# A change to a kernel

A Trainium2 kernel in raw Bass. Each change is traced through the code before it is run; then its result is given, and at the end why.

## The inputs

From the reference program:

~~~python
D_MODEL = 1024
BATCH = 1
SEQ = 512
DEPTH = 2
N_EVEN = (DEPTH + 1) // 2
N_ODD = DEPTH // 2
D_PLE = 256
EPS = 1e-6
CONV_GROUPS = 8
CONV_GROUP_DIM = 64
CONV_DIM = CONV_GROUPS * CONV_GROUP_DIM
CONV_WIDTH = 3
GMLP_HEADS = 8
GMLP_HEAD_DIM = 64
GMLP_DIM = GMLP_HEADS * GMLP_HEAD_DIM
GMLP_CHUNK = 128
EVEN_IN = 3 * CONV_DIM + 2 * GMLP_DIM
EVEN_MIX = CONV_DIM + GMLP_DIM
MLA_HEADS = 8
MLA_NOPE = 64
MLA_ROPE = 32
MLA_V = 64
MLA_QK = MLA_NOPE + MLA_ROPE
Q_LORA = 384
KV_LORA = 256
ROPE_THETA = 10000.0
ATTN_BLOCK = 128
MLSTM_HEADS = 4
MLSTM_QK = 64
MLSTM_V = 128
MLSTM_CHUNK = 64
ODD_IN = Q_LORA + KV_LORA + MLA_ROPE + 2 * MLSTM_HEADS * MLSTM_QK + 2 * MLSTM_HEADS * MLSTM_V + 2 * MLSTM_HEADS
ODD_MIX = MLA_HEADS * MLA_V + MLSTM_HEADS * MLSTM_V
D_FF = -(-8 * D_MODEL // (3 * 256)) * 256
DEPTH_2 = 1
GLA_HEADS = 4
GLA_DK_HEAD = 64
GLA_DV_HEAD = 128
GLA_DK = GLA_HEADS * GLA_DK_HEAD
GLA_DV = GLA_HEADS * GLA_DV_HEAD
GLA_GATE_RANK = 16
GLA_GATE_TAU = 16.0
def setup_inputs(seed=0):
    out = dict(first_inputs(seed))
    for name, value in second_inputs(seed + 1).items():
        if name != "x":
            out[name + "_2"] = value
    return out
def setup_inputs(seed=0):
    import zlib
    import numpy as np
    out = dict(_drawn_inputs(seed))
    spreads = {}
    factors = {'g_ple': 3.712,
     'ev_g_v': 3.423,
     'od_g_qa': 8.0,
     'od_g_kva': 7.628,
     'od_g_q': 8.0,
     'od_g_k': 8.0,
     'od_g_mh': 17.177,
     'gla_b_gate_2': 4.566,
     'gla_norm_2': 29.222,
     'swa_sinks_2': 64.0,
     'ffn_conv_b_2': 24.192,
     'norm_mix_pre_2': 3.241,
     'norm_mix_post_2': 6.798,
     'norm_ffn_pre_2': 4.791,
     'norm_ffn_post_2': 7.002,
     'gla_w_gate_up_2': 2.787,
     'pool_scale_2': 8.0,
     'w_branch_swa_2': 3.461}
    for name, (base, spread) in spreads.items():
        noise = np.random.default_rng([zlib.crc32(name.encode()), seed]).standard_normal(out[name].shape)
        drawn = base * np.exp(spread * noise) if base else spread * noise
        out[name] = __import__('jax').numpy.asarray(drawn.astype(out[name].dtype))
    for name, factor in factors.items():
        out[name] = (out[name] * factor).astype(out[name].dtype)
    return out
~~~

## The kernel

This version passes the check below. Parts that the changes do not touch are left out, as marked.

~~~python
from contextlib import ExitStack
import concourse.bass as bass
from concourse import mybir
F32 = mybir.dt.float32
F32R = mybir.dt.float32r
I32 = mybir.dt.int32
U32 = mybir.dt.uint32
ALU = mybir.AluOpType
ACT = mybir.ActivationFunctionType
AX_X = mybir.AxisListType.X
P = 128
T = 512
NT = T // P
D = 1024
DC = D // P
# ... lines 16 to 18 left out
FC = FF // P
SLOTS = 2
SLOT = 12 * P
BANKS = 4
# ... lines 23 to 56 left out
COLS = {}
# ... lines 58 to 73 left out
    base = {}
    for name, units, outs, works in STAGES:
        base[name] = (u, g, m)
# ... lines 77 to 80 left out
        self.banks, self.full, self.done = banks, full, done
    def bank(self, n):
        return self.banks[n % BANKS]
    def wait_full(self, eng, n, more=0):
        eng.wait_ge(self.full[n % BANKS], more + n // BANKS + 1)
    def wait_done(self, eng, n, more=0):
        eng.wait_ge(self.done[n % BANKS], more + n // BANKS + 1)
    def wait_free(self, eng, n, more=0):
        if n >= BANKS:
            eng.wait_ge(self.done[n % BANKS], more + n // BANKS)
# ... lines 91 to 93 left out
    def did(self, ins):
        ins.then_inc(self.sem, 1)
        self.n = self.n + 1
    def settle(self):
        self.eng.wait_ge(self.sem, self.n)
# ... lines 99 to 114 left out
def on(name):
    return any(s[0] == name for s in STAGES)
def ffn_units(up, down):
    return [("out", up, i) for i in range(2 * FC)] + [(("half", "out")[i % 2], down, i) for i in range(2 * DC)]
def fm(array, n, at=0):
    return [("out", array, at + i) for i in range(n)]
def tm(array, at=0):
# ... lines 122 to 175 left out
def build(nc, a, out):
    base, n_units = stage_bases()
    with ExitStack() as ctx:
        def sb(name, shape, dt=F32):
            return ctx.enter_context(nc.sbuf_tensor("s_" + name, shape, dt))
# ... lines 181 to 186 left out
        split_ring = sb("split_ring", [P, SLOTS, 2, SLOT], F32R)
        arena_at = nc.sbuf_base
        arena = sb("arena", [P, 2 * DC * T + 2 * FC * T])
        tmp = sb("tmp", [P, 4, T])
# ... lines 191 to 199 left out
        ms = sb("ms", [P, 64])
        ln_ms = sb("ln_ms", [P, 64])
# ... lines 202 to 208 stand in the diff
            for s in shape:
                n *= s
            v = arena[:, at:at + n]
            if len(shape) == 2:
                v = v.rearrange("p (a b) -> p a b", a=shape[0])
            if len(shape) == 3:
                v = v.rearrange("p (a b c) -> p a b c", a=shape[0], b=shape[1])
            return v, at + n
        def halves_of(name, at, n):
            v = nc.alloc_sbuf_tensor_at("s_" + name, [P, 2, n, T], F32R, offset=arena_at + 4 * at)
            return v[:], at + 2 * n * T
        hn, A = halves_of("hn", 0, DC)
        act, _ = halves_of("act", A, FC)
        y, Y_END = halves_of("y", A, DC)
        sq_hn, at = region(0, DC, T)
        o_buf, _ = region(at, DC, T)
        sq_rest, _ = region(A, DC, T)
        p_raw, at = region(Y_END + 4096, 2, T)
        p_in, _ = halves_of("p_in", at, 2)
        ws, at = region(Y_END, 8, P)
        z_pad, at = region(at, 2, 2 + T)
        conv, at = region(at, 2, T)
        u_g, at = region(at, 4, T)
        v_t, at = region(at, NT, 512)
        v_sq, at = region(at, 2, 512)
        b_row = arena[0:1, at:at + 8 * P].rearrange("p (a b) -> p a b", a=8)
        lat, LAT_END = halves_of("lat", Y_END, 5)
        mq, at = region(LAT_END, 2, T)
        mk, at = region(at, 2, T)
        mv, at = region(at, NT, 512)
        mo, at = region(at, NT, 512)
        lat_sq, _ = region(at, 5, T)
        rdiag, at = region(0, MLSTM_BLOCKS, P)
        dec, at = region(at, 2, T)
        sT, at = region(at, 2, T)
        hv, at = region(at, NT, 512)
        hv_sq, at = region(at, NT, 512)
        assert at <= A
        kv_t, at = region(0, NT, 1024)
        qk_sq, _ = region(at, 2, 1024)
        turn_tmp, _ = region(at, 4, T)
        probT, at = region(at, 4, T)
        probT2, at = region(at, 4, T)
        q_t, at = region(LAT_END, NT, 768)
        k_t, at = region(at, NT, 768)
        qT, at = region(at, 2, T)
        kT, at = region(at, 2, T)
        prob, at = region(at, 2, T)
        branch = []
        at = A
# ... lines 259 to 261 left out
        BRANCH_END = at
        gq, at = region(A, 2, T)
        gk, at = region(at, 2, T)
        cum, at = region(at, 2, T)
        kd, at = region(at, 2, T)
        gv, at = region(at, NT, 512)
        gr, at = region(at, NT, 512)
        pair, at = region(at, 2, 2, T)
        near, at = region(at, NT, 512)
        far, at = region(at, GLA_HEADS, 768)
        qd, at = region(at, 2, T)
        go, at = region(at, NT, 512)
# ... lines 274 to 285 stand in the diff
        g_low = tmp[0:16, 3, :]
        w_low = sb("w_low", [P, DC, 16])
        w_gate_up = sb("w_gate_up", [16, 256])
# ... lines 289 to 295 left out
        SW = {k: base["swa"][2] + i for i, k in enumerate(swa_order())} if on("swa") else {}
# ... lines 297 to 317 left out
        def col(name, c=0, n=1):
            return cols[:, COLS[name] + c:COLS[name] + c + n]
        def row(name, at, n):
            return rows[:, ROWS[name] + at:ROWS[name] + at + n]
        stream = Turns([ctx.enter_context(nc.psum_tensor(f"stream_bank{i}", [P, 512], F32)) for i in range(BANKS)],
                       sems("stream_full", BANKS), sems("stream_done", BANKS))
        work = Turns([ctx.enter_context(nc.psum_tensor(f"work_bank{i}", [P, 512], F32)) for i in range(BANKS)],
                     sems("work_full", BANKS), sems("work_done", BANKS))
        slot_loaded = sems("slot_loaded", SLOTS)
# ... lines 327 to 374 left out
        pad_ready = sem("pad_ready")
# ... lines 376 to 380 left out
        split_ready = sems("split_ready", SLOTS)
# ... lines 382 to 407 left out
        for name, units, _, _ in STAGES:
# ... lines 409 to 422 left out
        def wait_unit(eng, u, more=0):
            eng.wait_ge(split_ready[u % SLOTS], more + u // SLOTS + 1)
# ... lines 425 to 437 left out
        def _(sp):
# ... lines 439 to 441 left out
            for name, units, _, _ in STAGES:
                u0 = base[name][0]
                u = u0
                while u < u0 + units:
                    array, i = weights[u]
                    n = a[array].shape[2]
                    if u - u0 == SLOTS and FFN_UNITS == units:
                        with sp.Fori(1, 2 * FC // SLOTS) as r:
                            for j in range(SLOTS):
                                sp.wait_ge(split_ready[(u + j) % SLOTS], r + (u0 + j) // SLOTS)
                                sp.dma_start(ring[:, (u + j) % SLOTS, 0:n].unsqueeze(1),
                                             a[array][bass.ds(SLOTS * r + j, 1)].rearrange("a p n -> p a n")).then_inc(
# ... lines 454 to 456 left out
                    if u >= SLOTS:
                        sp.wait_ge(split_ready[u % SLOTS], u // SLOTS)
                    sp.dma_start(ring[:, u % SLOTS, 0:n], a[array][i]).then_inc(slot_loaded[u % SLOTS], 16)
# ... lines 460 to 466 left out
        def _(pool):
            def split(u, n, r=0, more=None, free=None):
                s = u % SLOTS
                pool.wait_ge(slot_loaded[s], 16 * (r + u // SLOTS + 1))
# ... lines 471 to 474 left out
                pool.wait_ge(w_high, (u if more is None else more) + 1)
                nc.gpsimd.tensor_tensor(split_ring[:, s, 1, 0:n], ring[:, s, 0:n], hi.bitcast(F32), ALU.subtract).then_inc(
                    split_ready[s], 1)
            def split_stage(name, skip=0):
                u0, g, _ = base[name]
# ... lines 480 to 537 left out
        def _(pe):
# ... lines 539 to 554 left out
            def product(o, w, x, start, stop):
                nc.tensor.matmul(o, w(0), x(0), start=start, stop=False)
                nc.tensor.matmul(o, w(0), x(1), start=False, stop=False)
                return nc.tensor.matmul(o, w(1), x(0), start=False, stop=stop)
            def feature_out(u, g, x, k_tiles, at=0, more_u=0, more_g=0, wait_x=None, signal=True, start=True, stop=True, k0=0):
                wait_unit(pe, u, more_u)
                for k in range(k_tiles):
                    if wait_x is not None:
                        wait_x(k)
                    mm = product(stream.bank(g)[:], lambda p: split_ring[:, u % SLOTS, p, at + k * P:at + (k + 1) * P],
                                 lambda p: x(k0 + k, p), start and k == 0, stop and k == k_tiles - 1)
                return mm
            def hn_in(k, p):
# ... lines 568 to 570 left out
            def token_outs(u, g, x, per_unit):
                for t in range(NT):
                    stream.wait_free(pe, g + t)
                for i in range(4):
                    wait_unit(pe, u + i)
                    for k in range(2):
                        for t in range(NT):
                            mm = product(stream.bank(g + t)[:], lambda p: x(2 * i + k, p)[:, t * P:(t + 1) * P],
                                         lambda p: split_ring[:, (u + i) % SLOTS, p, k * 512:(k + 1) * 512],
                                         i == 0 and k == 0, i == 3 and k == 1)
                            if i == 3 and k == 1:
                                mm.then_inc(stream.full[(g + t) % BANKS], 1)
                    if i < 3:
# ... lines 584 to 606 stand in the diff
                simple_outs(u, g, 16, hn_in, hn_wait("norm_mix0"))
                token_outs(u + 16, g + 16, hn_in, 2)
# ... lines 609 to 619 left out
                            mm = nc.tensor.matmul(o, ones[0:1, 0:64], b_row[0:1, head, :], start=False, stop=True)
                    mm.then_inc(work.full[(m + hp) % BANKS], 1)
# ... lines 622 to 635 stand in the diff
                def down(i, first):
                    for j in range(4):
                        pe.wait_ge(stream.done[(g2 + j) % BANKS], i + (g2 + j) // BANKS)
                        for half in range(2):
                            ux = u + 2 * j + half
                            wait_unit(pe, ux, 8 // SLOTS * i)
                            for k in range(11):
                                if first and j == 0:
                                    act_wait(11 * half + k)
                                mm = product(stream.bank(g2 + j)[:], lambda p: split_ring[:, ux % SLOTS, p, k * P:(k + 1) * P],
                                             lambda p: act[:, p, 11 * half + k, :], half == 0 and k == 0, half == 1 and k == 10)
                            mm.then_inc(stream.full[(g2 + j) % BANKS] if half else down_half, 1)
                down(0, True)
                down(1, False)
# ... lines 650 to 660 stand in the diff
                    for k in range(2):
                        mm = product(stream.bank(g + 2 * c + 1)[:],
                                     lambda p: split_ring[:, (u + c) % SLOTS, p, (8 + k) * P:(9 + k) * P],
                                     lambda p: p_in[:, p, k, :], k == 0, k == 1)
                    mm.then_inc(stream.full[(g + 2 * c + 1) % BANKS], 1)
            def odd_in():
                u, g, m = base["odd_in"]
                simple_outs(u, g, 9, hn_in, hn_wait("norm_mix1"))
                token_outs(u + 9, g + 9, hn_in, 2)
                token_outs(u + 13, g + 13, hn_in, 2)
# ... lines 671 to 745 left out
            def mla_up():
                u, g, _ = base["mla_up"]
# ... lines 748 to 802 left out
            def odd_out():
                u, g, _ = base["odd_out"]
# ... lines 805 to 828 left out
            def gla():
# ... lines 830 to 832 left out
                for n in range(LEVELS):
                    if n:
                        pe.wait_ge(pair_ready, n)
                    for q in range(NT):
                        m, r = GW["level", n, q], 64 * (q % 2)
                        work.wait_free(pe, m)
                        for o in range(4):
                            i, c = 2 * (q // 2) + o // 2, o % 2
                            cut = (slice(r, r + 64), c, slice(i * P, (i + 1) * P))
# ... lines 842 to 847 stand in the diff
                    k = lambda n: kd[r:r + 64, c, n * P:(n + 1) * P]
# ... lines 849 to 874 left out
                for head in range(GLA_HEADS):
                    m = GW["y", head]
                    work.wait_free(pe, m)
# ... lines 878 to 886 stand in the diff
                    for k in range(DC):
# ... lines 888 to 896 stand in the diff
                        for s in range(2):
# ... lines 898 to 902 left out
                            nc.tensor.matmul(work.bank(m)[:, at + 256 - w:at + 256], sqT[r:r + 64, n // 4, i * P:(i + 1) * P],
                                             skT[r:r + 64, 0, (i + 1) * P - w:(i + 1) * P], start=True, stop=True, skip_group_check=True)
# ... lines 905 to 910 left out
                    if n:
# ... lines 912 to 914 left out
                        for o in range(4):
                            mm = nc.tensor.transpose(work.bank(m)[:, o * P:(o + 1) * P], sprob[:, (n - 1) % 2, o * P:(o + 1) * P],
                                                     ident[:])
                        mm.then_inc(work.full[m % BANKS], 1)
                    if n and n % NT == 0:
                        j = n // NT - 1
# ... lines 921 to 928 stand in the diff
                                    mm = nc.tensor.matmul(work.bank(m)[64 * e:64 * e + 64, i * P:(i + 1) * P],
                                                          sv[:, i - 1 + b, 64 * e:64 * e + 64],
                                                          sprobT[:, i, (2 * e + b) * P:(2 * e + b + 1) * P],
                                                          start=(b == 1 or i > 0) and (b == 0 or i == 0), stop=(b == 1))
# ... lines 933 to 939 stand in the diff
                    pe.wait_ge(pd_ready, c + 1)
                    product(stream.bank(g + 4 + c)[:], lambda p: split_ring[:, (u + 4) % SLOTS, p, c * P:(c + 1) * P],
                            lambda p: pd[:, p, c, :], True, True).then_inc(stream.full[(g + 4 + c) % BANKS], 1)
            def merge():
                u, g, _ = base["merge"]
                for n in range(3 * DC):
                    b = n % 3
                    stream.wait_free(pe, g + 2 * n)
                    feature_out(u + n, g + 2 * n, hn_in, DC).then_inc(stream.full[(g + 2 * n) % BANKS], 1)
# ... lines 949 to 959 left out
            def block_out():
                u, g, _ = base["block_out"]
                simple_outs(u, g, 8, lambda k, p: merged[:, p, k, :], lambda k: pe.wait_ge(y_ready, DC + k + 1))
# ... lines 963 to 965 left out
            u, g, _ = base["even_out"]
            simple_outs(u, g, 8, y_in, lambda k: pe.wait_ge(y_ready, k + 1))
# ... lines 968 to 993 left out
        def _(scalar):
            steps = Steps(scalar, act_steps)
            calls = [0]
            def rsqrt_guess(n):
# ... lines 998 to 1001 left out
                nc.scalar.activation(rs0[:, 0:n], ln_ms[:, 0:n], ACT.Exp, scale=-0.5).then_inc(rs_guessed, 1)
            def norm(stage, src=None, ready=None):
# ... lines 1004 to 1006 left out
                for c in range(DC):
                    if post:
                        n = h_out(BEFORE[stage], c)
                        stream.wait_full(scalar, n)
                        nc.scalar.activation(o_buf[:, c, :], stream.bank(n)[:], ACT.Copy).then_inc(stream.done[n % BANKS], 1)
                for c in range(DC):
                    h_ready(scalar, stage, c)
                    nc.scalar.activation(squares_of(stage)[:, c, :], (o_buf if post else h)[:, c, :],
                                         ACT.Square).then_inc(sq_ready, 1)
# ... lines 1016 to 1023 stand in the diff
                        scalar.wait_ge(v_made, k + c + 1)
                        nc.scalar.activation(hn[:, 0, c, :], tmp[:, c % 4, :], ACT.Copy).then_inc(hi_made, 1)
            def even_in():
                u, g, m = base["even_in"]
                for j in range(4):
# ... lines 1029 to 1032 left out
                    nc.scalar.activation(tmp[:, j % 2, :], stream.bank(n)[:], ACT.Copy).then_inc(stream.done[n % BANKS], 1)
# ... lines 1034 to 1048 left out
            def ffn(stage):
# ... lines 1050 to 1054 left out
                with scalar.Fori(0, 2 * FC // 4) as i:
                    for j in (0, 2):
                        scalar.wait_ge(stream.full[(g + j) % BANKS], i + (g + j) // BANKS + 1)
                        scalar.wait_ge(stream.done[(g + j + 1) % BANKS], i + (g + j + 1) // BANKS)
                        nc.scalar.activation(tmp[:, j // 2, :], stream.bank(g + j)[:], ACT.Silu).then_inc(
                            stream.done[(g + j) % BANKS], 1)
            def ple(stage):
                g = base[stage][1]
                for c in range(DC):
# ... lines 1064 to 1067 left out
                    nc.scalar.activation(tmp[:, c % 2, :], stream.bank(n)[:], ACT.Sigmoid).then_inc(stream.done[n % BANKS], 1)
            def odd_in():
# ... lines 1070 to 1073 left out
                for c in range(2):
                    n = g + 5 + c
                    stream.wait_full(scalar, n)
                    nc.scalar.activation(mq[:, c, :], stream.bank(n)[:], ACT.Copy, scale=64 ** -0.5).then_inc(stream.done[n % BANKS], 1)
                for c in range(2):
                    n = g + 7 + c
                    stream.wait_full(scalar, n)
                    nc.scalar.activation(mk[:, c, :], stream.bank(n)[:], ACT.Copy).then_inc(stream.done[n % BANKS], 1)
                for t in range(NT):
                    n = g + 9 + t
                    stream.wait_full(scalar, n)
                    nc.scalar.activation(mv[:, t, :], stream.bank(n)[:], ACT.Copy).then_inc(stream.done[n % BANKS], 1)
# ... lines 1086 to 1089 left out
            def mlstm():
# ... lines 1091 to 1097 left out
                for n in range(MLSTM_BLOCKS + 1):
# ... lines 1099 to 1105 left out
                    if n:
# ... lines 1107 to 1109 left out
                        nc.scalar.activation(sT[:, (n - 1) % 2, 0:(i + 1) * P], work.bank(m)[:, 0:(i + 1) * P],
                                             ACT.Copy).then_inc(work.done[m % BANKS], 1)
# ... lines 1112 to 1114 left out
                        nc.scalar.activation(hv[:, i, head * P:(head + 1) * P], work.bank(m)[:, 0:P], ACT.Copy,
                                             scale=rden[:, n - 1:n]).then_inc(work.done[m % BANKS], 1)
# ... lines 1117 to 1120 left out
            def mla_up():
# ... lines 1122 to 1124 left out
                for n in range(16):
# ... lines 1126 to 1129 left out
                    nc.scalar.activation((q_t, kv_t)[kv][:, t, half * w:half * w + w], stream.bank(g + n)[:, 0:w], ACT.Copy,
                                         scale=lat_rs[:, NT * kv + t:NT * kv + t + 1]).then_inc(stream.done[(g + n) % BANKS], 1)
# ... lines 1132 to 1142 left out
            def mla():
                for n in range(MLA_BLOCKS + 1):
# ... lines 1145 to 1152 left out
                    if n:
# ... lines 1154 to 1158 left out
                        nc.scalar.activation((probT, probT2)[head % 2][:, 0:i + 1, i * P:(i + 1) * P],
                                             work.bank(m)[:, 0:(i + 1) * P].rearrange("p (a b) -> p a b", b=P),
                                             ACT.Copy).then_inc(work.done[m % BANKS], 1)
            def gla_in():
                g, m = base["gla_in"][1:]
                def copy(dst, n, scale=1.0, func=ACT.Copy):
                    stream.wait_full(scalar, n)
                    nc.scalar.activation(dst, stream.bank(n)[:], func, scale=scale).then_inc(stream.done[n % BANKS], 1)
                work.wait_full(scalar, m)
                nc.scalar.activation(g_low, work.bank(m)[0:16, :], ACT.Copy).then_inc(work.done[m % BANKS], 1)
                for c in range(2):
                    copy(gq[:, c, :], g + c, 64 ** -0.5)
                for c in range(2):
                    work.wait_full(scalar, m + 1 + c)
                    nc.scalar.activation(logit[:, c, :], work.bank(m + 1 + c)[:], ACT.Identity, bias=col("gla_b", c)).then_inc(
# ... lines 1174 to 1188 left out
                for t in range(NT):
                    copy(gr[:, t, :], g + 8 + t, func=ACT.Silu)
# ... lines 1191 to 1200 stand in the diff
                        nc.scalar.activation(kd[:, c, i * P:(i + 1) * P], cum[:, c, i * P:(i + 1) * P], ACT.Exp, scale=-1.0 / 16,
                                             bias=tot16[:, c, i:i + 1])
                    for slot, i in enumerate((1, 3, 2)):
                        nc.scalar.activation(qd[:, c, slot * P:(slot + 1) * P], cum[:, c, i * P:(i + 1) * P], ACT.Exp, scale=1.0 / 16)
                nc.scalar.activation(exp_tot[:], tot16[:], ACT.Exp).then_inc(far_exp, 1)
                for head in range(GLA_HEADS):
                    for part, lo, w in (("far_a", 0, 512), ("far_b", 512, 256)):
                        m = GW[part, head]
                        work.wait_full(scalar, m)
                        nc.scalar.activation(far[:, head, lo:lo + w], work.bank(m)[:, 0:w], ACT.Copy).then_inc(work.done[m % BANKS], 1)
                for i in range(NT):
                    m = GW["o", i]
                    work.wait_full(scalar, m)
                    nc.scalar.activation(go[:, i, :], work.bank(m)[:], ACT.Copy).then_inc(work.done[m % BANKS], 1)
                for i in range(NT):
                    work.wait_done(scalar, GW["o", i])
# ... lines 1217 to 1229 stand in the diff
                        scalar.wait_ge(sink_ready, n + 2)
                        if n >= 2:
                            work.wait_full(scalar, SW["turned", n - 2])
                        nc.scalar.activation(sink_m[:, 2 * n:2 * n + 2], sink_m[:, 2 * n:2 * n + 2], ACT.Exp)
                        for s in range(2):
                            x = nc.scalar.activation(sprob[:, n % 2, 256 * s:256 * s + 256], work.bank(m)[:, 256 * s:256 * s + 256],
                                                     ACT.Exp, bias=neg_m[:, 2 * n + s:2 * n + s + 1],
                                                     accum_out=den[:, 2 * n + s:2 * n + s + 1])
                        x.then_inc(work.done[m % BANKS], 1)
                    if n:
                        j, b = divmod(n - 1, 4)
                        m = SW["turned", n - 1]
                        work.wait_full(scalar, m)
                        if j and b == 0:
                            work.wait_full(scalar, SW["out", j - 1])
# ... lines 1245 to 1256 stand in the diff
                    o = g + 2 * n
# ... lines 1258 to 1262 left out
                    nc.scalar.activation(tmp[:, n % 2, :], stream.bank(o)[:], ACT.Sigmoid).then_inc(stream.done[o % BANKS], 1)
            def convffn():
                g = base["convffn"][1]
                scalar.preload_act_table_set("gelu_apprx_tanh_and_others")
                def body(i, first):
                    for j in range(4):
# ... lines 1269 to 1273 left out
                        nc.scalar.activation(tmp[:, j, :].unsqueeze(1), stream.bank(g + j)[:].unsqueeze(1), ACT.Identity,
                                             scale=cols[:, bass.ds(c + COLS["cw2"], 1)],
                                             bias=cols[:, bass.ds(c + COLS["cb"], 1)]).then_inc(conv_started, 1)
                        if not gate:
                            scalar.wait_ge(stream.done[(g + j - 1) % BANKS], i + (g + j - 1) // BANKS + 1)
                            nc.scalar.activation(tmp[:, j - 1, :], tmp[:, j - 1, :], ACT.Gelu_apprx_tanh).then_inc(gelu_ready, 1)
# ... lines 1280 to 1305 left out
            if on("norm_mix2"): norm("norm_mix2")
# ... lines 1307 to 1313 stand in the diff
            if on("convffn"): convffn()
            if on("norm_last"): norm("norm_last")
        @block.vector
        def _(dve):
# ... lines 1318 to 1331 left out
            def norm(stage, gain):
                m, k = base[stage][2], norm_no[stage]
                work.wait_full(dve, m)
                nc.vector.tensor_copy(stat[:, 0:NT], work.bank(m)[:, 0:NT]).then_inc(work.done[m % BANKS], 1)
# ... lines 1336 to 1349 stand in the diff
                k = DC * hn_no[stage]
                for c in range(DC + 1):
                    if c < DC:
                        if c >= 4:
# ... lines 1354 to 1359 stand in the diff
                                                ALU.subtract).then_inc(hn_ready, 1)
                dve.wait_ge(hn_ready, k + DC)
            def even_in():
# ... lines 1363 to 1365 left out
                for j in range(4):
# ... lines 1367 to 1372 left out
                    nc.vector.tensor_tensor(z[:, 2:2 + T], stream.bank(n + 1)[:], tmp[:, j % 2, :], ALU.mult).then_inc(
# ... lines 1374 to 1392 left out
                nc.vector.tensor_scalar(ms[:, 0:32], stat[:, 16:48], 1.0 / 64, EPS, ALU.mult, ALU.add).then_inc(ms_ready, 1)
# ... lines 1394 to 1413 left out
            def ffn(stage):
                g = base[stage][1]
                with dve.Fori(0, 2 * FC // 4) as i:
                    for j in (1, 3):
# ... lines 1418 to 1420 left out
                        nc.vector.tensor_tensor(v, stream.bank(g + j)[:], tmp[:, j // 2, :], ALU.mult).then_inc(
# ... lines 1422 to 1432 left out
            def ple(stage):
# ... lines 1434 to 1436 left out
                for c in range(DC):
# ... lines 1438 to 1444 left out
                    nc.vector.tensor_tensor(h[:, c, :], tmp[:, 2 + c % 2, :], h[:, c, :], ALU.add).then_inc(
# ... lines 1446 to 1474 left out
            def odd_in():
                g, m = base["odd_in"][1:]
                for c in range(5):
                    stream.wait_full(dve, g + c)
                    dve.wait_ge(lat_squared, c + 1)
                    nc.vector.tensor_scalar(tmp[:, c % 4, :], stream.bank(g + c)[:], col("g_qa", c), None, ALU.mult).then_inc(
                        stream.done[(g + c) % BANKS], 1)
                    stream.wait_done(dve, g + c)
                    keep_halves((lat[:, 0, c, :], lat[:, 1, c, :]), tmp[:, c % 4, :]).then_inc(lat_ready, 1)
# ... lines 1484 to 1556 left out
            def mla_up():
# ... lines 1558 to 1628 left out
                nc.vector.tensor_copy(stat[:, 0:1], k_pe[:, 0, 0:1]).then_inc(qk_ready, 1)
            def mla():
                def take_turned(name, dst, head):
                    m = AW[name, head]
                    work.wait_full(dve, m)
                    nc.vector.tensor_copy(dst[0:96, head % 2, :], work.bank(m)[0:96, :]).then_inc(work.done[m % BANKS], 1)
# ... lines 1635 to 1683 left out
            def gla():
# ... lines 1685 to 1713 left out
                nc.vector.tensor_copy(stat[:, 0:1], tot16[:, 0, 0:1]).then_inc(exponent_ready, 1)
# ... lines 1715 to 1731 left out
                for i in range(NT):
                    nc.vector.tensor_copy(stat[:, 60 + i:61 + i], near[:, i, 0:1]).then_inc(near_ready, 1)
# ... lines 1734 to 1738 left out
                nc.vector.tensor_scalar(ms[:, 0:16], stat[:, 0:16], 1.0 / P, EPS, ALU.mult, ALU.add).then_inc(ms_ready, 1)
# ... lines 1740 to 1744 left out
                    steps.settle()
                    nc.vector.tensor_tensor(go[:, t, :], go[:, t, :], gr[:, t, :], ALU.mult).then_inc(go_ready, 1)
                for head in range(GLA_HEADS):
                    bank_halves(branch[0][:, :, head, :], GW["y", head], slice(0, P))
            def swa():
                nc.vector.tensor_scalar(neg_sink[:], row("sinks", 0, 8), -1.0, None, ALU.mult).then_inc(sink_ready, 1)
                dve.wait_ge(sink_ready, 1)
                for n in range(SWA_BLOCKS + 1):
                    if n < SWA_BLOCKS:
                        m = SW["scores", n]
                        two = slice(2 * n, 2 * n + 2)
                        q_head = 4 * (n % 2) + n // 4
                        own = lambda x: x[:, q_head:q_head + 1].to_broadcast([P, 2])
                        work.wait_full(dve, m)
                        steps.did(nc.vector.tensor_reduce(neg_m[:, two], work.bank(m)[:].rearrange("p (s b) -> p s b", s=2),
                                                          AX_X, ALU.max, negate=True))
                        steps.settle()
                        nc.vector.tensor_tensor(neg_m[:, two], neg_m[:, two], own(neg_sink), ALU.min).then_inc(m_ready, 1)
                        dve.wait_ge(m_ready, MLSTM_BLOCKS + MLA_BLOCKS + n + 1)
                        nc.vector.tensor_tensor(sink_m[:, two], neg_m[:, two], own(row("sinks", 0, 8)), ALU.add).then_inc(sink_ready, 1)
                        work.wait_done(dve, m)
                        steps.did(nc.vector.tensor_tensor(den[:, two], den[:, two], sink_m[:, two], ALU.add))
                        steps.settle()
                        steps.did(nc.vector.reciprocal(rden[:, two], den[:, two]))
                        steps.settle()
                        for s in range(2):
                            p = sprob[:, n % 2, 256 * s:256 * s + 256]
                            x = nc.vector.tensor_scalar(p, p, rden[:, 2 * n + s:2 * n + s + 1], None, ALU.mult)
                            if s == 0:
                                steps.did(x)
                        x.then_inc(sprob_ready, 1)
                    if n and n % NT == 0:
                        j = n // NT - 1
                        bank_halves(branch[1][:, :, j, :], SW["out", j], slice(0, P))
            def pool():
                g = base["pool"][1]
                nc.vector.memset(pu[:, :, 0:16], 0.0).then_inc(pad_ready, 1)
                dve.wait_ge(pad_ready, 1)
                dve.wait_ge(freq_ready, 2)
                for c in range(4):
                    stream.wait_done(dve, g + c)
                    src = pu[:, c, :]
                    for r in range(c + 1):
                        k, lo = 1 << r, (2 << r) - 1
                        dst = psum_a[:, r % 2, :]
                        steps.did(nc.vector.tensor_tensor(dst[:, lo:16 + T], src[:, lo:16 + T], src[:, lo - k:16 + T - k], ALU.add))
                        steps.settle()
                        src = dst
                    w = 2 << c
                    steps.did(nc.vector.tensor_tensor(stat[:, 0:w], src[:, 16:16 + w], inv_count[:, 0:w], ALU.mult))
                    v = tmp[:, c, :]
                    steps.did(nc.vector.scalar_tensor_tensor(v[:, w:T], src[:, 16 + w:16 + T], 1.0 / w, pu[:, c, 16 + w:16 + T],
                                                             ALU.mult, ALU.subtract))
                    steps.settle()
                    steps.did(nc.vector.tensor_tensor(v[:, 0:w], stat[:, 0:w], pu[:, c, 16:16 + w], ALU.subtract))
                    steps.settle()
                    keep_halves((pd[:, 0, c, :], pd[:, 1, c, :]), v).then_inc(pd_ready, 1)
                    dve.wait_ge(pd_ready, c + 1)
                for c in range(4):
                    n = g + 4 + c
                    stream.wait_full(dve, n)
                    nc.vector.tensor_scalar(tmp[:, c, :], stream.bank(n)[:], col("pool_scale", c), None, ALU.mult).then_inc(
                        stream.done[n % BANKS], 1)
                    stream.wait_done(dve, n)
                    keep_halves((branch[2][:, 0, c, :], branch[2][:, 1, c, :]), tmp[:, c, :]).then_inc(branch_ready, 1)
                dve.wait_ge(branch_ready, 4)
            def merge():
                g = base["merge"][1]
                for n in range(3 * DC):
# ... lines 1814 to 1817 left out
                    nc.vector.tensor_tensor(tmp[:, 3 if b == 0 else 2, :], stream.bank(o)[:], tmp[:, n % 2, :], ALU.mult).then_inc(
# ... lines 1819 to 1823 left out
                    if b == 2:
                        keep_halves((merged[:, 0, c, :], merged[:, 1, c, :]), tmp[:, 3, :]).then_inc(y_ready, 1)
                        dve.wait_ge(y_ready, DC + c + 1)
            def convffn():
                g = base["convffn"][1]
                def body(i):
                    for j in range(4):
# ... lines 1831 to 1834 left out
                        nc.vector.scalar_tensor_tensor(tmp[:, j, 1:T], o[:, 0:T - 1], cols[:, bass.ds(c + COLS["cw1"], 1)],
                                                       tmp[:, j, 1:T], ALU.mult, ALU.add).then_inc(dve_steps, 1)
                        dve.wait_ge(dve_steps, steps.n + 6 * i + j + (j > 1) + 1)
                        nc.vector.scalar_tensor_tensor(tmp[:, j, 2:T], o[:, 0:T - 2], cols[:, bass.ds(c + COLS["cw0"], 1)],
                                                       tmp[:, j, 2:T], ALU.mult, ALU.add).then_inc(stream.done[(g + j) % BANKS], 1)
                        if not gate:
# ... lines 1841 to 1843 left out
                            nc.vector.tensor_tensor(v, v, tmp[:, j - 1, :], ALU.mult).then_inc(conv_product, 1)
# ... lines 1845 to 1893 left out
def lay_out(i):
# ... lines 1895 to 1921 left out
    at = np.cumsum([0, 384, 256, 32, 256, 256, 512, 512, 8])
# ... lines 1923 to 1930 left out
    at = np.cumsum([0, 256, 256, 512, 16, 512, 512, 128, 128, 512, 3072])
# ... lines 1932 to 1939 left out
    swa = i["w_branch_swa_2"][0].reshape(2, 4, 64, D).transpose(1, 0, 2, 3).reshape(512, D)
# ... lines 1941 to 1960 left out
~~~

## The check

Each version is built for the chip and then run in the instruction-level simulator with its race detector on. The run must end, and the outputs must be finite and agree with the reference within bounds. A version can fail by a data race, a semaphore race, a deadlock, NaN or inf, wrong values, a read of memory that it has not written, or a refusal by the build. The simulator fills memory that was never written with NaN and refuses most reads of bytes that still belong to an earlier tile.

## Change 1, to the kernel above

~~~diff
--- before.py
+++ after.py
@@ -202,7 +202,6 @@
         rs0 = sb("rs0", [P, 64])
         rt = sb("rt", [P, 2, 64])
         rstd = sb("rstd", [P, 64])
-        rstd_rows = sb("rstd_rows", [P, T])
         stat = sb("stat", [P, 64])
         def region(at, *shape):
             n = 1
@@ -274,12 +273,12 @@
         go_sq = pair.rearrange("p a b c -> p (a b) c")
         logit = near[:, 0:2, :]
         log_p = near[:, 2:4, :]
-        sqT, at = region(BRANCH_END, 4, T)
+        sqT, at = region(at, 4, T)
         skT, at = region(at, 1, T)
         sv, at = region(at, NT, P)
-        sprob, at = region(at, 2, T)
+        sprob, at = region(BRANCH_END, 2, T)
         sprobT, at = region(at, NT, T)
-        pu, at = region(BRANCH_END, 4, 16 + T)
+        pu, at = region(at, 4, 16 + T)
         psum_a, at = region(at, 2, 16 + T)
         pd, at = halves_of("pd", at, 4)
         merged, at = halves_of("merged", BRANCH_END, DC)
@@ -584,23 +583,10 @@
                         mm.then_inc(k_units, 1)
             def hn_wait(stage):
                 return lambda k: pe.wait_ge(hn_ready, DC * hn_no[stage] + k + 1)
-            def first_outs(outs, x, wait_x):
-                for u, g in outs:
-                    stream.wait_free(pe, g)
-                    wait_unit(pe, u)
-                for k in range(DC):
-                    wait_x(k)
-                    for u, g in outs:
-                        mm = product(stream.bank(g)[:], lambda p: split_ring[:, u % SLOTS, p, k * P:(k + 1) * P],
-                                     lambda p: x(k, p), k == 0, k == DC - 1)
-                        if k == DC - 1:
-                            mm.then_inc(stream.full[g % BANKS], 1)
             def simple_outs(u, g, n, x, wait_x):
-                if wait_x is not None:
-                    first_outs([(u, g), (u + 1, g + 1)], x, wait_x)
-                for i in range(0 if wait_x is None else 2, n):
+                for i in range(n):
                     stream.wait_free(pe, g + i)
-                    feature_out(u + i, g + i, x, DC).then_inc(
+                    feature_out(u + i, g + i, x, DC, wait_x=wait_x if i == 0 else None).then_inc(
                         stream.full[(g + i) % BANKS], 1)
             def even_in():
                 u, g, m = base["even_in"]
@@ -622,14 +608,14 @@
             def ffn(stage, norm_stage):
                 u, g, _ = base[stage]
                 wait_hn = hn_wait(norm_stage)
-                def up(i, j0):
-                    for j in range(j0, 4):
+                def up(i, first):
+                    for j in range(4):
                         pe.wait_ge(stream.done[(g + j) % BANKS], i + (g + j) // BANKS)
-                        feature_out(u + j, g + j, hn_in, DC, more_u=i * (4 // SLOTS)).then_inc(stream.full[(g + j) % BANKS], 1)
-                first_outs([(u, g), (u + 1, g + 1)], hn_in, wait_hn)
-                up(0, 2)
+                        feature_out(u + j, g + j, hn_in, DC, more_u=i * (4 // SLOTS),
+                                    wait_x=wait_hn if first and j == 0 else None).then_inc(stream.full[(g + j) % BANKS], 1)
+                up(0, True)
                 with pe.Fori(1, 2 * FC // 4) as i:
-                    up(i, 0)
+                    up(i, False)
                 u, g2 = u + 2 * FC, g + 2 * FC
                 def act_wait(k):
                     pe.wait_ge(act_ready, FC * FFN_NO[stage] + k + 1)
@@ -650,11 +636,10 @@
             def ple(stage, norm_stage, layer):
                 u, g, _ = base[stage]
                 wait_hn = hn_wait(norm_stage)
-                first_outs([(u, g), (u + 1, g + 2)], hn_in, wait_hn)
                 for c in range(DC):
-                    if c > 1:
-                        stream.wait_free(pe, g + 2 * c)
-                        feature_out(u + c, g + 2 * c, hn_in, DC).then_inc(stream.full[(g + 2 * c) % BANKS], 1)
+                    stream.wait_free(pe, g + 2 * c)
+                    feature_out(u + c, g + 2 * c, hn_in, DC, wait_x=wait_hn if c == 0 else None).then_inc(
+                        stream.full[(g + 2 * c) % BANKS], 1)
                     stream.wait_free(pe, g + 2 * c + 1)
                     if c == 0:
                         pe.wait_ge(p_split, layer + 1)
@@ -842,6 +827,9 @@
                             lhs, rhs = (pair[cut[0], n % 2, c, cut[2]],) * 2 if n else (gk[cut], gq[cut])
                             mm = nc.tensor.matmul(work.bank(m)[:, o * P:(o + 1) * P], lhs, rhs, start=True, stop=True)
                         mm.then_inc(work.full[m % BANKS], 1)
+                    if n < 5:
+                        swa_in(n)
+                swa_in(5)
                 pe.wait_ge(far_ready, 1)
                 for head in range(GLA_HEADS):
                     r, c = 64 * (head % 2), head // 2
@@ -878,9 +866,11 @@
                     for t in range(NT):
                         mm = nc.tensor.transpose(work.bank(m)[:, t * P:(t + 1) * P], go[:, t, head * P:(head + 1) * P], ident[:])
                     mm.then_inc(work.full[m % BANKS], 1)
-            def swa():
+            def swa_in(n):
                 u, g, _ = base["swa"]
-                simple_outs(u, g, 5, hn_in, None)
+                if n < 5:
+                    simple_outs(u + n, g + n, 1, hn_in, None)
+                    return
                 stream.wait_free(pe, g + 5)
                 wait_unit(pe, u + 5)
                 for t in range(NT):
@@ -888,9 +878,13 @@
                         mm = product(stream.bank(g + 5)[:, t * P:(t + 1) * P], lambda p: hn[:, p, k, t * P:(t + 1) * P],
                                      lambda p: split_ring[:, (u + 5) % SLOTS, p, k * P:(k + 1) * P], k == 0, k == DC - 1)
                 mm.then_inc(stream.full[(g + 5) % BANKS], 1)
-                for n in range(5):
+            def swa():
+                g = base["swa"][1]
+                for n in range(6):
                     stream.wait_done(pe, g + n)
                 for n in range(SWA_BLOCKS + 1):
+                    if n % 4 == 1:
+                        simple_outs(base["pool"][0] + n // 4, base["pool"][1] + n // 4, 1, hn_in, None)
                     if n < SWA_BLOCKS:
                         m, r = SW["scores", n], 64 * (n % 2)
                         work.wait_free(pe, m)
@@ -921,8 +915,6 @@
                         m = SW["out", j]
                         work.wait_free(pe, m)
                         work.wait_done(pe, SW["turned", n - 1])
-                        if j == 0:
-                            stream.wait_done(pe, g + 5)
                         for i in range(NT):
                             for e in range(2):
                                 for b in range(0 if i else 1, 2):
@@ -933,7 +925,6 @@
                         mm.then_inc(work.full[m % BANKS], 1)
             def pool():
                 u, g, _ = base["pool"]
-                simple_outs(u, g, 4, hn_in, None)
                 wait_unit(pe, u + 4)
                 for c in range(4):
                     stream.wait_free(pe, g + 4 + c)
@@ -1016,8 +1007,6 @@
                 if stage.startswith("norm_ple"):
                     scalar.dma_start(p_raw, a["p" + stage[-1]]).then_inc(p_loaded, 16)
                 rsqrt_guess(NT)
-                work.wait_full(scalar, m + 1)
-                nc.scalar.activation(rstd_rows[:], work.bank(m + 1)[:], ACT.Copy).then_inc(work.done[(m + 1) % BANKS], 1)
                 if not post:
                     k = DC * hn_no[stage]
                     for c in range(DC):
@@ -1191,10 +1180,18 @@
             def decays(n):
                 scalar.wait_ge(exponent_ready, n)
                 nc.scalar.activation(pair[:, n % 2], pair[:, n % 2], ACT.Exp, scale=1.0 / 16).then_inc(decay_ready, 1)
+            def swa_in(c):
+                g = base["swa"][1]
+                dst = (sqT[:, c, :] if c < 4 else skT[:, 0, :] if c == 4 else sv.rearrange("p a b -> p (a b)"))
+                stream.wait_full(scalar, g + c)
+                nc.scalar.activation(dst, stream.bank(g + c)[:], ACT.Copy, scale=64 ** -0.5 if c < 4 else 1.0).then_inc(
+                    stream.done[(g + c) % BANKS], 1)
             def gla():
                 scalar.preload_act_table_set(LNEXP)
                 for n in range(3, LEVELS):
                     decays(n)
+                    swa_in(n - 3)
+                swa_in(5)
                 scalar.wait_ge(exponent_ready, LEVELS)
                 for c in range(2):
                     for i in range(NT - 1):
@@ -1217,13 +1214,13 @@
                     nc.scalar.activation(go_sq[:, i, :], go[:, i, :], ACT.Square).then_inc(go_squared, 1)
                 rsqrt_guess(16)
             def swa():
-                g = base["swa"][1]
-                for c in range(6):
-                    dst = (sqT[:, c, :] if c < 4 else skT[:, 0, :] if c == 4 else sv.rearrange("p a b -> p (a b)"))
-                    stream.wait_full(scalar, g + c)
-                    nc.scalar.activation(dst, stream.bank(g + c)[:], ACT.Copy, scale=64 ** -0.5 if c < 4 else 1.0).then_inc(
-                        stream.done[(g + c) % BANKS], 1)
                 for n in range(SWA_BLOCKS + 1):
+                    if n % 4 == 2:
+                        c = n // 4
+                        g = base["pool"][1]
+                        stream.wait_full(scalar, g + c)
+                        nc.scalar.activation(pu[:, c, 16:16 + T], stream.bank(g + c)[:], ACT.Copy).then_inc(
+                            stream.done[(g + c) % BANKS], 1)
                     if n < SWA_BLOCKS:
                         m = SW["scores", n]
                         scalar.wait_ge(m_ready, MLSTM_BLOCKS + MLA_BLOCKS + n + 1)
@@ -1245,12 +1242,6 @@
                         i, e = 2 * (b // 2), b % 2
                         nc.scalar.activation(sprobT[:, i:i + 2, 256 * e:256 * e + 256],
                                              work.bank(m)[:].rearrange("p (a b) -> p a b", a=2), ACT.Copy).then_inc(work.done[m % BANKS], 1)
-            def pool():
-                g = base["pool"][1]
-                scalar.wait_ge(pad_ready, 1)
-                for c in range(4):
-                    stream.wait_full(scalar, g + c)
-                    nc.scalar.activation(pu[:, c, 16:16 + T], stream.bank(g + c)[:], ACT.Copy).then_inc(stream.done[(g + c) % BANKS], 1)
             def merge():
                 g = base["merge"][1]
                 for n in range(3 * DC):
@@ -1307,7 +1298,6 @@
             if on("gla_in"): gla_in()
             if on("gla"): gla()
             if on("swa"): swa()
-            if on("pool"): pool()
             if on("merge"): merge()
             if on("norm_post"): norm("norm_post")
             if on("norm_ffn2"): norm("norm_ffn2")
@@ -1336,14 +1326,20 @@
                 work.wait_done(dve, m)
                 nc.vector.tensor_scalar(ms[:, 0:NT], stat[:, 0:NT], 1.0 / D, EPS, ALU.mult, ALU.add).then_inc(ms_ready, 1)
                 rsqrt(NT)
-                work.wait_done(dve, m + 1)
+                work.wait_full(dve, m + 1)
+                rstd_rows = work.bank(m + 1)
                 if k == 0:
                     dve.wait_ge(tables_loaded, 16 * N_TABLES)
                 if stage in ("norm_post", "norm_last"):
                     for c in range(DC):
-                        steps.did(nc.vector.scalar_tensor_tensor(tmp[:, c % 4, :], o_buf[:, c, :], col(gain, c), rstd_rows[:],
-                                                                 ALU.mult, ALU.mult))
-                        steps.settle()
+                        x = nc.vector.scalar_tensor_tensor(tmp[:, c % 4, :], o_buf[:, c, :], col(gain, c), rstd_rows[:],
+                                                           ALU.mult, ALU.mult)
+                        if c < DC - 1:
+                            steps.did(x)
+                            steps.settle()
+                        else:
+                            x.then_inc(work.done[(m + 1) % BANKS], 1)
+                            work.wait_done(dve, m + 1)
                         nc.vector.tensor_tensor(h[:, c, :], h[:, c, :], tmp[:, c % 4, :], ALU.add).then_inc(h_updated, 1)
                     dve.wait_ge(h_updated, DC * (1 if stage == "norm_post" else 2))
                     return
@@ -1354,6 +1350,9 @@
                             dve.wait_ge(hn_ready, k + c - 3)
                         nc.vector.scalar_tensor_tensor(tmp[:, c % 4, :], h[:, c, :], col(gain, c), rstd_rows[:], ALU.mult,
                                                        ALU.mult).then_inc(v_made, 1)
+                    if c == DC:
+                        nc.vector.tensor_copy(stat[:, 0:1], rstd_rows[:, 0:1]).then_inc(work.done[(m + 1) % BANKS], 1)
+                        work.wait_done(dve, m + 1)
                     if c:
                         dve.wait_ge(hi_made, k + c)
                         nc.vector.tensor_tensor(hn[:, 1, c - 1, :], tmp[:, (c - 1) % 4, :], hn[:, 0, c - 1, :].bitcast(F32),
~~~

### Trace

1. Hunks in order.
 - `rstd_rows` loses its SBUF tensor (512 floats per partition).
 - `sqT`, `skT`, `sv` move behind `go`; `sprob` starts at `BRANCH_END`; `pu`, `psum_a`, `pd` follow `sprobT`.
 - `first_outs` goes; `simple_outs`, `ffn` and `ple` on PE use `wait_x` on the first output.
 - PE `gla` calls `swa_in(n)` for n < 5 and then `swa_in(5)`; `swa` waits for six stream banks and issues the four first `pool` outputs at n = 1, 5, 9, 13.
 - Scalar `norm` no longer copies bank m+1; Scalar `gla` copies the swa banks; Scalar `swa` fills `pu` at n = 2, 6, 10, 14; Scalar `pool` goes, with its `pad_ready` wait.
 - Vector `norm` reads `work.bank(m + 1)` directly and increments `work.done` for it.

2. Are the new Vector operands legal? `scalar_tensor_tensor(tmp, h, col, rstd_rows)` has one tensor input in PSUM; `h`, `o_buf` and the scalar column are in SBUF. The Trainium skill's PSUM page allows one PSUM tensor input per VectorE instruction. Legal.

3. Is bank m+1 released once, after its last read? Post path: c = 0..6 use `steps.did`, and c = 7 carries `x.then_inc(work.done[(m + 1) % BANKS], 1)`, followed by `work.wait_done(dve, m + 1)` before the add reads `tmp`. Other path: c = 0..7 read the bank; at c = 8 the `tensor_copy` into `stat[:, 0:1]` increments, behind eight readers on the strict FIFO Vector queue. The removed Scalar increment is replaced by exactly one. The earlier reader of `stat`, the `ms` operation, incremented `ms_ready`, on which the guess and `rsqrt` depend. No `work.done` count changes.

4. Do `wait_x` on the first output alone cover the rest? The i = 0 output waits for k = 0..7, so `hn_ready` has reached its final count before i = 1 issues. The ffn case is the same with `first and j == 0`, and ple with `c == 0`. The change costs overlap only.

5. The arena, in floats. `down` runs 11 tiles per half, so FC = 22 and the arena has 2·8·512 + 2·22·512 = 8192 + 22528 = 30720. A = 8192.
 GLA layout: gq 9216, gk 10240, cum 11264, kd 12288, gv 14336, gr 16384, pair 18432, near 20480, far 23552, qd 24576, go 26624 (end of each).
 Then sqT 28672, skT 29184, sv 29696. These fit, and lie apart from every gla buffer, so writing them during `gla` meets no live gla data.

6. The second chain starts at `BRANCH_END`. The loop that builds `branch` is in left-out lines, but the printed uses index three branches, four 512-wide chunks and two halves, from `at = A`: 3·4096 = 12288, so BRANCH_END is 20480.
 sprob ends at 21504, sprobT at 23552, pu (4·528 = 2112) at 25664, psum_a (1056) at 26720, and pd (2·4·512 = 4096) at 30816.
 That is 96 floats, 384 bytes, beyond 30720. Before the change pd ended at 27744.

7. What catches the overrun? `halves_of` uses `alloc_sbuf_tensor_at(..., offset=arena_at + 4 * at)`, a fresh tensor at an address, not a slice of `arena`, so no slice bound applies. The only printed assertion is `assert at <= A`, elsewhere. The next allocation after `arena` is `tmp = sb("tmp", [P, 4, T])`; 30720·4 = 122880 bytes is a multiple of 128, so on consecutive allocation tmp begins where the arena ends. The tail of pd is offsets 4000..4095, that is `pd[:, 1, 3, 416:512]`, which is the same bytes as `tmp[:, 0, 0:96]`.

8. Is that alias harmless in time? First Vector loop of `pool`: c = 0 builds `v = tmp[:, 0, :]`, splits it and waits `pd_ready` 1; c = 3 builds `tmp[:, 3, :]` and writes pd chunk 3. At that write tmp chunk 0 is dead, so the write itself spoils nothing.
 Second loop, c = 0: `stream.wait_full(dve, n)` with n = g+4, then `tensor_scalar(tmp[:, c, :], stream.bank(n)...)` writes all of tmp chunk 0, including pd's tail.
 PE reads that tail in its c = 3 trip: `pe.wait_ge(pd_ready, c + 1)`, so 4, then `product(... lambda p: pd[:, p, c, :] ...)`, whose second matmul streams p = 1.
 Which edge orders the two? Vector waited only for full of g+4, raised by the c = 0 product; PE waits only for `pd_ready` 4, the weight slot and a free bank. Full of g+7, the first proof that the c = 3 read ended, is awaited by Vector at its c = 3 trip, three trips too late. After `pd_ready` 4 both sides are released together: an unordered write against a read of the same SBUF bytes, on every schedule.

9. The `pu` fills: pu covers 23552..25664, over qd and part of go. Scalar writes it after `stream.wait_full(scalar, g + c)` for an output that PE issued in `swa` at n = 1, behind the gla transposes of `go`; matmuls complete in program order. The dropped `pad_ready` wait guarded disjoint columns: the memset covers 0:16, the copies 16:528. Vector reads after `stream.wait_done(dve, g + c)`. psum_a and pd overlay sqT, skT and sv only after Vector has seen `SW["out", 3]` full, behind all their readers.

10. sprob and sprobT overlay `far`, but their first writes follow scores or turned banks that PE fills after the y matmuls that read `far`. Pool trips: PE n = 1, 5, 9, 13 and Scalar n = 2, 6, 10, 14 give c = 0..3 each, the Scalar one trip later, so no cycle shows.

11. Scalar `gla` calls `swa_in(n - 3)` for n = 3..LEVELS-1 and then 5; PE calls 0..5. This is complete if LEVELS is 8, a diagonal level plus seven pair levels; the constant is in left-out lines. PE's `swa_in(4)` needs bank g freed by Scalar's `swa_in(0)`, after `decays(3)`, whose inputs depend on earlier levels. No deadlock shows.

12. Weighing: the norm and the interleaving close. The certain fault is the 384-byte overrun of pd into tmp chunk 0, met when Vector's scaling write has no order against PE's last pool product. The race detector should report it before any value comparison. A builder bound on the placed tensor is the main alternative, but the address lies inside SBUF. The forecast is a data race.

Verdict before the run: it fails with a data race (chance of passing: 7 in 100).

### Result

The version failed with a data race.

~~~text
RaceCondition: Single-core race (core 0)
WRITE(s_tmp) without proper synchronization with prior op READ(s_pd_57) which is PE instruction #6927, but this WRITE is only synchronized with PE instructions through #6919.
Prior Instruction I-7880 :  PE Matmult out=[dt.float32@stream_bank2_set:[[512, 128], [1, 512]]] in=[dt.float32r@s_pd_57_set+3584:[[4096, 128], [1, 512]], dt.float32r@s_split_ring_set+3456:[[6144, 128], [1, 128]]] start_tensor_calc=False stop_tensor_calc=False tile_size=(128, 128) tile_position=(0, 0) 
Current Instruction I-13370 : DVE TensorScalarPtr wait:S[stream_full3]>=57 out=[dt.float32@s_tmp_set:[[2048, 128], [1, 512]]] in=[dt.float32@stream_bank3_set:[[512, 128], [1, 512]], dt.float32@s_cols_set+99:[[279, 128], [1, 1]]] op0=AluOpType.mult reverse0=False op1=AluOpType.bypass reverse1=False apply_transpose=False is_tensor_scalar_addr=False is_scalar_tensor_tensor=False is_tensor_tensor_scan=False negate_second_output=False  update:S[stream_done3]++1
~~~

## Trying a fix

Steps 6 to 8 found it: the WRITE(s_tmp) is Vector's tensor_scalar after stream_full3>=57, and the unordered READ(s_pd_57), PE #6927 at offset 3584, is pd[:, 1, 3, :], whose last 96 floats are tmp's. The repair can bring pd inside the arena; psum_a can reuse the space of the dead sprob.

~~~diff
--- before.py
+++ after.py
@@ -280,5 +280,5 @@
         sprobT, at = region(at, NT, T)
         pu, at = region(at, 4, 16 + T)
-        psum_a, at = region(at, 2, 16 + T)
+        psum_a, _ = region(BRANCH_END, 2, 16 + T)
         pd, at = halves_of("pd", at, 4)
         merged, at = halves_of("merged", BRANCH_END, DC)
~~~

With psum_a at 20480 to 21536, pd runs from 25664 to 29760, below 30720, so it no longer shares bytes with tmp. psum_a covers sprob and 32 floats of sprobT; Vector writes it only after taking SW["out", 3], behind their last readers. pd now meets more of go, but its readers are finished by then. What remains is a fault in the left-out lines or in a later norm that the race hid. Chance of passing: 89 in 100.

The patched version passed the check.

The run confirms the new layout under the check; the patched version was not run on a chip. The patch cures the fault and keeps the interleaving. It adds no wait, but `psum_a` now relies on `swa` being finished with `sprob`. "pd now meets more of go" is loose: in the failing version `pd` met none of it; now it covers the last 960 floats, 25664 to 26624. `halves_of` still has no bound.

## Why change 1 failed

The deciding rule, in code and message, is that a write needs an order after an earlier read of the same bytes. Before the change `pd` ended inside the arena, so Vector's early write to `tmp` needed no such order. The Trainium skill's overview calls unsynchronised access to one memory by two engines a real hazard, so a chip may feed PE scaled outputs in place of residuals; not run.

The trace in hindsight. The forecast was right: the message confirms the layout of step 6 and the missing order of step 8, down to half 1 of chunk 3 and the Vector trip c = 0. One clause is false: step 10 says that the y matmuls read `far`, but the printed loop over `GW["y", head]` transposes `go`, as step 9 says; what reads `far` is in left-out lines. The forecast does not rest on it. The "six stream banks" of step 1 are six turns on four banks, since `BANKS = 4`.

Step 9 is incomplete: `psum_a`, from 25664 to 26720, lies mostly over `go`, which ends at 26624, and over only 96 floats of `sqT`.

Step 6 took three branches from left-out lines, and step 7 assumed that `tmp` follows the arena directly; the reported pair bears out both. Step 11's LEVELS of 8 rested on a left-out constant, which the message does not settle. The pass of the patched version agrees with steps 10 and 11 that no deadlock shows.

To carry over. When a change chains overlaid buffers behind one another in a fixed arena, add up the end of the last one against the arena's size, above all where a view is placed by address and no slice bounds it; then name the next allocation and look for an order between each access to it and each access to the overrunning view on the shared bytes, wherever one of the two is a write.
